# A change to a kernel

A Trainium2 kernel in raw Bass. Each change is traced through the code before it is run; then its result is given, and at the end why.

## The inputs

From the reference program:

~~~python
D_MODEL = 1024
BATCH = 1
SEQ = 256
DEPTH = 4
N_MIXERS = 3
N_A = (DEPTH + 2) // 3
N_B = (DEPTH + 1) // 3
N_C = DEPTH // 3
N_HEADS = 16
HEAD_DIM = D_MODEL // N_HEADS
D_FF = ((8 * D_MODEL // 3 + 127) // 128) * 128
ROPE_THETA = 500000.0
ROT_DIM = HEAD_DIM // 4
Q_BLOCK = 128
EPS = 1e-6
NEG = -1e30
MOBA_BLOCK = 256
MOBA_TOPK = 3
MOBA_Q_CHUNK = 32
MLA_Q_RANK = 384
MLA_KV_RANK = 256
MLA_NOPE = 64
MLA_ROPE = 32
MLA_V = 64
MLA_IN = MLA_Q_RANK + MLA_KV_RANK + MLA_ROPE
DEPTH_2 = 2
H_A = 4
DH_A = 64
W_A = H_A * 2 * DH_A
ROPE_THETA_2 = 10000.0
H_B = 8
N_B_2 = 64
W_B = H_B * N_B_2
R_W = 64
R_A = 64
R_G = 160
RWKV_LN_EPS = 64e-5
H_C = 4
DK_C = 128
DV_C = 128
W_C = H_C * DK_C
HGRN_CHUNK = 32
D_FF_2 = 2816
N_MOD = 9
P_A = 3 * W_A
P_B = 3 * W_B + R_W + R_A + R_G
P_C = 4 * W_C
P_G = 3 * D_MODEL
P_TOTAL = P_A + P_B + P_C + P_G
_drawn_inputs = setup_inputs
def setup_inputs(seed=0):
    out = dict(first_inputs(seed))
    for name, value in second_inputs(seed + 1).items():
        if name != "x":
            out[name + "_2"] = value
    return out
def setup_inputs(seed=0):
    import zlib
    import numpy as np
    out = dict(_drawn_inputs(seed))
    spreads = {}
    factors = {'norm_ffn1': 3.247,
     'norm_ffn2': 3.848,
     'mla_q_norm': 8.0,
     'mla_kv_norm': 8.0,
     'final_norm': 2.759,
     'norm_w_2': 6.021,
     'qk_norm_w_2': 22.105,
     'lambda_qk_2': 5.908,
     'subln_w_2': 200.0,
     'rwkv_w2_2': 4.087,
     'rwkv_a0_2': 8.0,
     'rwkv_k_k_2': 200.0,
     'rwkv_k_a_2': 4.399,
     'rwkv_ln_w_2': 200.0,
     'rwkv_ln_b_2': 200.0,
     'hgrn_lower_bounds_2': 8.0,
     'hgrn_norm_w_2': 37.126}
    for name, (base, spread) in spreads.items():
        noise = np.random.default_rng([zlib.crc32(name.encode()), seed]).standard_normal(out[name].shape)
        drawn = base * np.exp(spread * noise) if base else spread * noise
        out[name] = __import__('jax').numpy.asarray(drawn.astype(out[name].dtype))
    for name, factor in factors.items():
        out[name] = (out[name] * factor).astype(out[name].dtype)
    return out
~~~

## The kernel

This version passes the check below. Parts that the changes do not touch are left out, as marked.

~~~python
import math
from contextlib import ExitStack
import numpy as np
import concourse.bass as bass
from concourse import mybir
F32 = mybir.dt.float32
F32R = mybir.dt.float32r
I32 = mybir.dt.int32
ALU = mybir.AluOpType
ACT = mybir.ActivationFunctionType
AX = mybir.AxisListType
P = 128
D = 1024
KC = D // P
SEQ = 256
NT = SEQ // P
# ... lines 17 to 35 left out
H_B, N_B = 8, 64
# ... lines 37 to 44 left out
BC = W_B // P
BLK = 64
LEVELS = [1, 2, 4, 8, 16, 32, 64]
VEC_1 = {"gains": 0, "q_norm": 12 * KC, "kv_norm": 12 * KC + 3, "c": 12 * KC + 5, "index": 13 * KC + 5}
VEC_1_ROWS = 13 * KC + 5 + NT
VEC_2 = {}
# ... lines 51 to 54 left out
    VEC_2[_name] = _row
# ... lines 56 to 60 left out
def rounded(ap):
    return ap.bitcast(F32R)
# ... lines 63 to 68 left out
    def half(self, per, add=0):
# ... lines 70 to 76 left out
class Events:
    def __init__(self, sem, *names):
        self.sem, self.first, self.order = sem, {}, []
        for name, times in names:
            self.first[name] = len(self.order) + 1
            self.order += [name] * times
        self.raised = 0
    def at(self, layer, name, k=0):
        return self.sem, layer * len(self.order) + self.first[name] + k
    def next(self, name):
        assert self.order[self.raised % len(self.order)] == name, (name, self.raised)
        self.raised += 1
        return self.sem, 1
class Counts:
    def __init__(self):
        self.load = 0
# ... lines 93 to 98 left out
        self.rounded = 0
# ... lines 100 to 103 left out
        self.lin = 0
# ... lines 105 to 121 left out
        self.load = self.first = self.first + loads
# ... lines 123 to 131 left out
def program(nc, A, out):
    ctx = ExitStack()
    with ctx:
        def sb(name, shape, dt=F32):
            return ctx.enter_context(nc.sbuf_tensor(name, shape, dt))
        def sem(name):
            return ctx.enter_context(nc.semaphore(name))
        bank = [ctx.enter_context(nc.psum_tensor(f"bank{i}", [P, 512], F32)) for i in range(8)]
        proj_ps = bank[0:2]
# ... lines 141 to 148 left out
        xT = sb_whole("xT", [P, KC, SEQ])
        o_all = sb_whole("o_all", [P, KC, SEQ])
        oT = [o_all[:, i * BC:(i + 1) * BC, :] for i in range(2)]
        arena = sb_whole("arena", [P, ARENA])
# ... lines 153 to 157 left out
        xg_hi, xg_lo = sb_hybrid("xg_hi", [P, KC, SEQ]), sb_hybrid("xg_lo", [P, KC, SEQ])
# ... lines 159 to 165 left out
        o_hi = [sb_hybrid(f"o_hi{i}", [P, BC, SEQ]) for i in range(2)] + [last_o_hi]
# ... lines 167 to 183 left out
        def view(*shape):
            size = int(np.prod(shape))
            at, place[0] = place[0], place[0] + size
            assert place[0] <= ARENA, place[0]
            flat = arena[:, at:at + size]
            names = "abcd"[:len(shape)]
            return flat if len(shape) == 1 else flat.rearrange(
                f"p ({' '.join(names)}) -> p {' '.join(names)}", **dict(zip(names, shape)))
# ... lines 192 to 196 left out
        vec = sb("vec", [P, 5, P])
# ... lines 198 to 261 left out
        lows = sb("lows", [P, 6, BC])
# ... lines 263 to 274 left out
        k1, b1 = view(BC, SEQ), view(BC, SEQ)
        kr_in = view(BC, 2, P)
        k_end, b_end = view(BC, P), view(BC, P)
        v_tok = view(NT, W_B)
        w_tok, u_neg = view(W_B), view(W_B)
        assert place[0] <= ARENA
        place[0] = 0
        mats_first = view(8, 4, P)
        inv, invT, y_sb, part = ([view(4, P) for _ in range(2)] for _ in range(4))
        kb_tok = view(2, W_B)
        state = view(BC, P)
        place[0] = 9 * BC * SEQ + 3 * SEQ
        for chains in (inv, invT, y_sb, part):
            chains += [view(4, P) for _ in range(2)]
        late_mats = [x[:].rearrange("p a n -> p (a n)").rearrange("p (q k n) -> p q k n", q=4, k=4) for x in wdown]
        def mats(t, q):
            return mats_first[:, q] if t == 0 else late_mats[q // 4][:, q % 4]
        def chain_mats(u, kind):
            return mats_first[:, 4 * u:4 * u + 4, kind] if u < 2 else late_mats[u - 2][:, :, kind]
        place[0] = 0
# ... lines 295 to 301 stand in the diff
        q_raw = modrow[:, 0, :]
        f_raw = lora_w[:, 0:2, :].rearrange("p a n -> p (a n)")
        g_raw = oT[1][:].rearrange("p c s -> p (c s)")
        const_in = sem("const_in")
        x_in = sem("x_in")
# ... lines 307 to 330 left out
        ln_ev = sem("ln_ev")
# ... lines 332 to 346 left out
        rw_v = Events(sem("rwkv_vector"), ("kk_sq", 1), ("rk", 1), ("expo", 1), ("scaled", 1),
                      ("mats", 16), ("xt", 4), ("x", 4 * LV), ("un0", 1), ("state_c", 1), ("un1", 1),
                      ("ln_ss", 1), ("ln", 1), ("out", 1))
        rw_pe = Events(sem("rwkv_tensor"), ("lora", 1), ("kk_ss", 1), ("vtok", 1), ("bonus", 1), ("kb_turn", 1),
                       ("mat", 16), ("x0", 4), ("w0", 1), ("u0", 1), ("o0", 1), ("state", 1),
                       ("w1", 1), ("u1", 1), ("o1", 1))
        rw_y, rw_z = Events(sem("rwkv_y"), ("y", 4 * LV)), Events(sem("rwkv_z"), ("z", 4 * LV))
        rw_act = Events(sem("rwkv_scalar"), ("lora_in", 1), ("lora_out", 1), ("kk_norm", 1), ("vtok_c", 1),
                        ("exps", 1), ("kb_c", 1), ("x0c", 4), ("yc", 4 * LV), ("wc0", 1), ("oc0", 1),
                        ("wc1", 1), ("oc1", 1))
        rw_pool = Events(sem("rwkv_pool"), ("et", 4 * LV), ("ln_rs", 1))
        n_lv = len(LEVELS) + 1
        hg_abs, hg_ln = Events(sem("hgrn_abs"), ("abs", 1)), Events(sem("hgrn_ln"), ("ln", 1))
        hb_abs, hb_ln = Events(sem("hgrn_abs_lb"), ("abs", 1)), Events(sem("hgrn_ln_lb"), ("ln", 1))
        hg_ex = Events(sem("hgrn_exp"), ("ex", n_lv))
        hg_x = Events(sem("hgrn_x"), ("x", n_lv))
# ... lines 363 to 369 stand in the diff
        hg_in = Events(sem("hgrn_in"), ("in", 1))
        low_d, low_s = sem("low_d"), sem("low_s")
        y_ready = sem("y_ready")
        hy_hi, hy_lo, hy_read = sem("hybrid_hi"), sem("hybrid_lo"), sem("hybrid_rest_read")
        hy_in = [[sem(f"hybrid_in{odd}_{half}") for half in range(2)] for odd in range(2)]
        parts_hi = Events(sem("parts_hi"), ("x", 2), ("o0", 1), ("o1", 1), ("o2", 2), ("y", 4))
        parts_lo = Events(sem("parts_lo"), ("x", 2), ("o0", 1), ("o1", 1), ("o2", 2), ("y", 4))
# ... lines 377 to 529 left out
        def _(sp):
# ... lines 531 to 601 left out
            def gate_block(l, b, w, lo):
# ... lines 603 to 610 left out
                for half in range(2):
                    chunks = slice(half * kc // 2, (half + 1) * kc // 2)
                    sp.dma_start(dst[:, chunks], src[:, chunks, lo:lo + 512]).then_inc(hy_in[b % 2][half], DMA)
# ... lines 614 to 676 left out
        def _(pe):
# ... lines 678 to 697 left out
            def turn_x(t, scaled):
# ... lines 699 to 706 left out
                for h in range(2):
                    for c in range(BC):
                        cols = slice((BC * h + c) * P, (BC * h + c + 1) * P)
# ... lines 710 to 826 left out
            def linear(src, kc, blocks, mid=None):
                turned()
                for lo, width in blocks:
                    w = Step(n.load)
                    rhs = wproj[w.odd][:, 0:kc * width].rearrange("p (c n) -> p c n", c=kc)
                    for t in range(NT):
                        if n.lin:
                            pe.wait_ge(ln_ev, 2 * n.lin - 1 + t)
# ... lines 835 to 837 left out
            def attend(kind, mid=None):
# ... lines 839 to 904 left out
                def values(i, hd):
                    pe.wait_ge(at_ptc, i.n(2, 1 + hd))
                    if i.s >= 1 and hd == 0:
                        pe.wait_ge(at_o, i.n())
                    dv = P if kind == "diff" else DH
                    if kind == "mla":
                        v = [qkv[i.odd][:, t, 192 + P * hd + MLA_NOPE:192 + P * (hd + 1)] for t in range(NT)]
                    elif kind == "diff":
                        v = [pair_qkv(kind, i, n.pair)[:, t, 256:384] for t in range(NT)]
                    else:
                        v = [qkv[i.odd][:, t, 256 + DH * hd:256 + DH * (hd + 1)] for t in range(NT)]
                    o = aux_ps[:, 0:4 * dv].rearrange("p (h t d) -> p h t d", h=2, t=NT)
                    nc.tensor.matmul(o[:, hd, 0], probT[:, hd, 0:P], v[0], start=True, stop=True)
                    nc.tensor.matmul(o[:, hd, 1], probT[:, hd, P:2 * P], v[0], start=True, stop=False)
                    nc.tensor.matmul(o[:, hd, 1], probT[:, hd, 2 * P:3 * P], v[1], start=False,
                                     stop=True).then_inc(at_pv, 1)
# ... lines 921 to 999 left out
            def project_f(blocks, banks=proj_ps, free=False):
                for b, (lo, width) in enumerate(blocks):
                    w = Step(n.load)
                    slot = wproj[w.odd][:, 0:KC * width].rearrange("p (c n) -> p c n", c=KC)
                    for half in range(2):
                        if half == 0:
                            pe.wait_ge(w_in[w.odd], n.dmas(w, 2))
                        if not free:
                            pe.wait_ge(ln_ev, 2 * n.lin - 1 + half)
# ... lines 1009 to 1036 left out
            def token_rows(t, ps):
                w = Step(n.load)
                project(w, t, xT, wproj[w.odd][:, :].rearrange("p (c n) -> p c n", c=KC), KC, ps=ps)
                if t == NT - 1:
                    n.loaded(1, 2)
                    n.lin += 1
            def rwkv(l):
# ... lines 1044 to 1046 left out
                for c in range(BC):
                    dst = slice((c % 2) * SEQ, (c % 2 + 1) * SEQ)
                    cols = slice(c * P, (c + 1) * P)
# ... lines 1050 to 1078 left out
                pe.wait_ge(ln_ev, 2 * n.lin)
# ... lines 1080 to 1105 left out
                for u in range(4):
                    pe.wait_ge(*rw_v.at(l, "xt", u))
                    if u == 3:
                        pe.wait_ge(ln_ev, 2 * n.lin)
# ... lines 1110 to 1123 left out
                def corrections(s):
# ... lines 1125 to 1129 left out
                    for q in range(4):
                        cols = slice(q * P, (q + 1) * P)
# ... lines 1132 to 1143 left out
                for t in range(NT):
# ... lines 1145 to 1147 left out
                    for q in range(8):
                        cols = slice(q * N_B, (q + 1) * N_B)
# ... lines 1150 to 1155 left out
                    for q in range(8):
                        cols = slice(q * N_B, (q + 1) * N_B)
# ... lines 1158 to 1161 left out
                    for q in range(8):
                        cols = slice(q * N_B, (q + 1) * N_B)
# ... lines 1164 to 1170 left out
                    if t == 0:
                        for c in range(BC):
                            cols = slice(c * P, (c + 1) * P)
# ... lines 1174 to 1178 left out
            def split_linear(l, b, x, w_x, kc, mid=None):
# ... lines 1180 to 1183 left out
                def products(t, of_x, of_w, start, stop):
                    for c in range(kc):
                        if t == 0 and c % (kc // 2) == 0:
# ... lines 1187 to 1189 left out
                            elif of_w == "lo":
# ... lines 1191 to 1193 left out
                        last = nc.tensor.matmul(proj_ps[t][:, :], rounded(x_of[of_x][:, c, t * P:(t + 1) * P]),
                                                rounded(w_of[of_w][:, c, :]), start=start and c == 0,
                                                stop=stop and c == kc - 1, skip_group_check=True)
                    return last
                pe.wait_ge(ln_ev, 2 * n.lin - 1)
# ... lines 1199 to 1201 left out
                pe.wait_ge(ln_ev, 2 * n.lin)
                products(1, "hi", "lo", True, False).then_inc(hy_read, 1)
                products(1, "hi", "hi", False, False)
                if mid is not None:
                    mid()
                products(1, "lo", "hi", False, True).then_inc(proj_done, 1)
# ... lines 1208 to 1218 stand in the diff
                    last = nc.tensor.matmul(down_ps[q // 4][:, (q % 4) * P:(q % 4 + 1) * P], hk[:, c, toks],
                                            hq[:, c, toks], start=True, stop=True)
                last.then_inc(*hg_s.next("s"))
                for i in range(n_lv):
                    pe.wait_ge(*hg_x.at(l, "x", i))
                    if i >= 1:
                        pe.wait_ge(*hg_acc.at(l, "acc", i - 1))
                    x = h_x[i % 2]
                    banks = down_ps[2:4] if i % 2 == 0 else down_ps[0:2]
                    if i < len(LEVELS):
                        for q in range(8):
                            c, toks = q // 2, slice((q % 2) * P, (q % 2 + 1) * P)
                            last = nc.tensor.matmul(banks[q // 4][:, (q % 4) * P:(q % 4 + 1) * P], x[:, c, toks],
                                                    x[:, c, toks], start=True, stop=True)
                    else:
                        for c in range(BC):
# ... lines 1235 to 1251 stand in the diff
                pe.wait_ge(at_o, n.pair)
                turn(BC)
                rwkv(l)
                hgrn(l)
                def ready(name, k):
                    return {"hi": [parts_hi.at(l, name, j) for j in range(k)],
                            "lo": [parts_lo.at(l, name, j) for j in range(k)]}
                for i in range(3):
                    for h in range(2):
                        b = 4 * i + 2 * h
                        split_linear(l, b, (xg_hi, xg_lo), ready("x", 2), KC)
# ... lines 1263 to 1265 left out
                        split_linear(l, b + 1, (o_hi[i], o_lo[i]), ready(f"o{i}", 2 if i == 2 else 1), BC)
# ... lines 1267 to 1269 left out
                split_linear(l, 12, (xg_hi, x_lo), ready("y", 4), KC)
# ... lines 1271 to 1300 left out
        def _(act):
# ... lines 1302 to 1311 left out
            def round_x(t):
                for h in range(2):
                    n.rounded += 1
                    act.wait_ge(x_full, n.rounded)
                    toks = slice(t * P, (t + 1) * P)
                    nc.scalar.copy(rounded(x_hi_parts[h][:, :, toks]),
                                   xT[:, BC * h:BC * (h + 1), toks]).then_inc(x_rounded, 1)
            def round_columns(f, w, src=None, parts=range(2)):
                src = wproj[w.odd] if src is None else src
                for half in parts:
                    act.wait_ge(f_in[f.odd][half], f.half(2 * DMA, 2 * DMA))
                    cols = slice(half * BC * 512, (half + 1) * BC * 512)
                    nc.scalar.copy(rounded(wproj_hi[w.odd][:, cols]), src[:, cols]).then_inc(cols_hi, 1)
            def round_rows(f):
                act.wait_ge(d_in[f.odd], f.half(DMA, DMA))
                nc.scalar.copy(rounded(wdown_hi[f.odd][:]), wdown[f.odd][:]).then_inc(rows_rounded, 1)
            def copy_odd(kc, gain=None, bias=None, dst=xT):
                for g in range(1, (kc + 1) // 2, 2):
                    act.wait_ge(tr_odd, n.odd + 1)
                    for c in range(2 * g, min(2 * g + 2, kc)):
                        src = aux_ps[:, (c - 2 * g) * SEQ:(c - 2 * g + 1) * SEQ]
                        if gain is None:
                            last = nc.scalar.copy(dst[:, c, :], src)
                        elif bias is None:
                            last = nc.scalar.activation(dst[:, c, :], src, ACT.Copy, scale=gain(c))
                        else:
                            last = nc.scalar.activation(dst[:, c, :], src, ACT.Identity, scale=gain(c), bias=bias(c))
                    last.then_inc(ev_odd, 1)
                    n.odd += 1
                n.even += ((kc + 1) // 2 + 1) // 2
            def ffn(scaled, lead, ffn_next, final=False, besides={}):
                def step(k, st, w):
# ... lines 1344 to 1360 left out
                    nc.scalar.copy(rounded(actT_hi[st.odd][:, :]), turn_ps[:, :]).then_inc(ff_copied, 1)
# ... lines 1362 to 1386 left out
            def attend(kind):
                def evac(i, w, t):
# ... lines 1389 to 1396 left out
                    else:
                        nc.scalar.copy(pair_qkv(kind, i, n.pair)[:, t, 0:width],
                                       proj_ps[t][:, 0:width]).then_inc(at_ev, 1)
# ... lines 1400 to 1433 left out
                def copy_pt(i, hd):
# ... lines 1435 to 1437 left out
                    nc.scalar.copy(probT[:, hd, :], down_ps[2 + hd][:, 0:384]).then_inc(at_ptc, 1)
# ... lines 1439 to 1493 left out
            def mla():
                for b, (lo, width) in enumerate(MLA_BLOCKS):
                    for t in range(NT):
                        act.wait_ge(proj_done, 2 * n.load + 1 + t)
                        nc.scalar.activation(mla_c[:, t, lo:lo + width], proj_ps[t][:, 0:width], ACT.Copy,
                                             scale=rstd[:, t:t + 1]).then_inc(ln_ev, 1)
# ... lines 1500 to 1511 left out
            def keep(dst, banks, halves):
                for half in halves:
                    act.wait_ge(proj_done, 2 * n.load + 1 + half)
                    nc.scalar.copy(dst[:, half * 512:(half + 1) * 512], banks[half][:, :]).then_inc(ln_ev, 1)
# ... lines 1516 to 1518 left out
            def rwkv(l):
# ... lines 1520 to 1530 left out
                act.wait_ge(ln_ev, 2 * n.lin)
# ... lines 1532 to 1566 left out
                nc.scalar.copy(kb_tok[:, 1], down_ps[3][:, :]).then_inc(*rw_act.next("kb_c"))
                keep(g_raw, (down_ps[0], aux_ps), range(1, 2))
                y_ps = (proj_ps[0], proj_ps[1], turn_ps, aux_ps)
                for u in range(4):
                    act.wait_ge(*rw_pe.at(l, "x0", u))
                    nc.scalar.copy(inv[u].rearrange("p q n -> p (q n)"), y_ps[u][:, :]).then_inc(*rw_act.next("x0c"))
# ... lines 1573 to 1576 left out
                for t in range(NT):
                    act.wait_ge(*rw_pe.at(l, f"w{t}"))
                    nc.scalar.copy(w_tok, turn_ps[:, :]).then_inc(*rw_act.next(f"wc{t}"))
                    act.wait_ge(*rw_pe.at(l, f"o{t}"))
                    nc.scalar.copy(tok[:, t, 0:W_B], proj_ps[t][:, :]).then_inc(*rw_act.next(f"oc{t}"))
            def round_block(l, b, halves=range(2)):
                st = Step(n.load + b)
                kc = BC if b % 2 and b < 12 else KC
                if 2 < b < 12 and b % 2:
                    act.wait_ge(proj_done, 2 * (n.load + b - 2) + 2)
                for half in halves:
                    act.wait_ge(hy_in[b % 2][half], DMA * (HYB // 2 * l + b // 2 + 1))
                    chunks = slice(half * kc // 2, (half + 1) * kc // 2)
                    src = wproj[st.odd][:, 0:kc * 512].rearrange("p (c n) -> p c n", c=kc)
                    nc.scalar.copy(rounded(block_hi(b)[:, chunks, :]), src[:, chunks, :]).then_inc(hy_hi, 1)
            def hgrn(l):
                w, b_at = VEC_2["ln_w"], VEC_2["ln_b"]
                flat = "p c s -> p (c s)"
                act.wait_ge(*hg_abs.at(l, "abs"))
                nc.scalar.activation(h_t, h_t, ACT.Exp, scale=-1.0)
                act.drain()
                nc.scalar.activation(h_t, h_t, ACT.Ln, bias=1.0).then_inc(*hg_ln.next("ln"))
# ... lines 1599 to 1616 stand in the diff
                    act.drain()
                    nc.scalar.activation(h_t, h_t, ACT.Ln, bias=1.0).then_inc(*hb_ln.next("ln"))
                for i, m in enumerate(LEVELS + [P]):
                    act.wait_ge(*hg_upd.at(l, "upd", i))
                    if i >= 1:
                        act.wait_ge(*hg_x.at(l, "x", i - 1))
# ... lines 1623 to 1634 stand in the diff
            def hybrid(l):
                attend("diff")
                copy_odd(BC, lambda c: vec[:, 1 + l, VEC_2["subln"]:VEC_2["subln"] + 1], None, oT[0])
                rwkv(l)
                hgrn(l)
                for b in range(0, 12, 2):
                    for t in range(NT):
                        if t == 0:
                            act.wait_ge(ln_ev, 2 * (n.lin + b))
                        act.wait_ge(proj_done, 2 * (n.load + b) + 1 + t)
                        nc.scalar.activation(gate[:, t, :], proj_ps[t][:, :], ACT.Sigmoid).then_inc(ln_ev, 1)
                    if b == 0:
                        at = VEC_2["hnorm"]
                        for g, (ps, done, seen) in enumerate(((turn_ps, tr_even, n.even), (aux_ps, tr_odd, n.odd))):
                            act.wait_ge(done, seen + 1)
                            nc.scalar.activation(rounded(o_hi[2][:, 2 * g:2 * g + 2, :]),
                                                 ps[:, :].rearrange("p (c s) -> p c s", c=2), ACT.Copy,
                                                 scale=vec[:, 1 + l, at:at + 1]).then_inc(*parts_hi.next("o2"))
# ... lines 1653 to 1657 left out
                for g in range(4):
                    ps, done, seen = ((turn_ps, tr_even, n.even), (aux_ps, tr_odd, n.odd))[g % 2]
                    act.wait_ge(done, seen + 1 + g // 2)
                    nc.scalar.copy(rounded(xg_hi[:, 2 * g:2 * g + 2, :]),
                                   ps[:, :].rearrange("p (c s) -> p c s", c=2)).then_inc(*parts_hi.next("y"))
# ... lines 1663 to 1680 left out
            def conditioning():
                act.wait_ge(vec_ready, 1)
                nc.scalar.activation(cond[:, :], vec[:, 0, VEC_1["c"]:VEC_1["c"] + KC], ACT.Silu).then_inc(cond_ready, 1)
# ... lines 1684 to 1686 left out
            def constants():
# ... lines 1688 to 1692 left out
                nc.scalar.activation(lows[:, 3], lows[:, 3], ACT.Ln, bias=1.0).then_inc(low_s, 1)
            def bounds():
                act.wait_ge(low_d, 2)
                nc.scalar.activation(lows[:, 2], lows[:, 1], ACT.Exp).then_inc(low_s, 1)
# ... lines 1697 to 1731 left out
        def _(v):
            n = Counts()
            V = nc.vector
            def rest_of_columns(f, w, src=None, parts=range(2)):
                src = wproj[w.odd] if src is None else src
                for half in parts:
                    v.wait_ge(cols_hi, f.n(2, 1 + half))
                    cols = slice(half * BC * 512, (half + 1) * BC * 512)
                    V.tensor_tensor(rounded(wproj_lo[w.odd][:, cols]), src[:, cols], wproj_hi[w.odd][:, cols],
                                    ALU.subtract).then_inc(cols_lo, 1)
            def rest_of_rows(f):
                v.wait_ge(rows_rounded, f.n(1, 1))
                V.tensor_tensor(rounded(wdown_lo[f.odd][:]), wdown[f.odd][:], wdown_hi[f.odd][:],
                                ALU.subtract).then_inc(rows_lo, 1)
            def take_x(t, gain, split):
# ... lines 1747 to 1762 left out
                if split:
                    for h in range(2):
                        n.rounded += 1
                        v.wait_ge(x_rounded, n.rounded)
                        V.tensor_tensor(rounded(x_lo[:, BC * h:BC * (h + 1), toks]), xT[:, BC * h:BC * (h + 1), toks],
                                        x_hi_parts[h][:, :, toks], ALU.subtract).then_inc(x_split, 1)
# ... lines 1769 to 1803 left out
            def ffn(ffn_next, then, row=None, rows={}, layer=None, besides={}):
                scaled = row is not None
                def step(k, st, w):
# ... lines 1807 to 1820 left out
                    V.tensor_tensor(rounded(actT_lo[st.odd][:, :]), turn_ps[:, :], actT_hi[st.odd][:, :],
                                    ALU.subtract).then_inc(act_split, 1)
# ... lines 1823 to 1841 left out
                for t in range(NT):
# ... lines 1843 to 1846 left out
                    for h in range(2):
                        cols = slice(h * 512, (h + 1) * 512)
# ... lines 1849 to 1873 left out
            def attend(kind, layer=None):
# ... lines 1875 to 1931 left out
                def stick(i, u, hd):
# ... lines 1933 to 1941 left out
                    V.tensor_tensor(s, s, f, ALU.subtract).then_inc(sb_arg, 1)
# ... lines 1943 to 1996 left out
            def add_linear(blocks, then, gated=False):
                for lo, width in blocks:
                    for t in range(NT):
                        v.wait_ge(proj_done, 2 * n.load + 1 + t)
                        piece = hid[:, t, lo:lo + width]
                        if gated:
                            V.tensor_tensor(tok[:, t, lo:lo + width], proj_ps[t][:, 0:width],
                                            modrow[:, 1, lo:lo + width], ALU.mult).then_inc(ln_ev, 1)
                            v.drain()
                            V.tensor_tensor(piece, piece, tok[:, t, lo:lo + width], ALU.add)
                        else:
                            V.tensor_tensor(piece, piece, proj_ps[t][:, 0:width], ALU.add).then_inc(ln_ev, 1)
# ... lines 2009 to 2053 left out
            def mod_columns(l):
                V.tensor_tensor(modcol[:, l], modcol[:, l], vec[:, 3 + l, 0:MOD_ROWS], ALU.add)
                v.drain()
                cols = modcol[:, l].rearrange("p (a b) -> p a b", a=3)
                for k in (0, 2):
                    V.tensor_scalar(cols[:, k, 2 * KC:3 * KC], cols[:, k, 2 * KC:3 * KC], 0.5, None, ALU.mult)
                w = vec[:, 1 + l, VEC_2["norm_w"]:VEC_2["norm_w"] + 3 * KC].rearrange("p (a b) -> p a b", a=3)
                return V.scalar_tensor_tensor(modA[:, l], cols[:, :, KC:2 * KC], 1.0, w, ALU.add, ALU.mult)
# ... lines 2062 to 2065 left out
            def layer_scalars(l):
                mu, ka, sub = VEC_2["mu"], VEC_2["k_a"], VEC_2["subln"]
                V.tensor_scalar(one_less[:, 0:15], vec[:, 1 + l, mu:mu + 15], -1.0, 1.0, ALU.mult, ALU.add)
                V.tensor_scalar(one_less[:, 15:19], vec[:, 1 + l, ka:ka + BC], -1.0, 1.0, ALU.mult, ALU.add)
                V.tensor_scalar(vec[:, 1 + l, sub:sub + 1], vec[:, 1 + l, sub:sub + 1], 1.0 - lam_init(l), None,
# ... lines 2071 to 2076 stand in the diff
                    return vec[:, 1 + l, at:at + 1]
                for b, (lo, width) in enumerate(RWKV_BLOCKS):
                    for half in range(2):
                        n.shift += 1
                        v.wait_ge(shift_part, n.shift)
                        for q, dst in shift_places(b, half):
                            m = min(P, width - (2 * half + q) * P)
                            mu = scalars("mu", 4 * b + 2 * half + q)
                            last = V.scalar_tensor_tensor(dst[0:m, 1:SEQ], proj_ps[half][0:m, q * SEQ:(q + 1) * SEQ - 1],
                                                          mu[0:m], dst[0:m, 1:SEQ], ALU.mult, ALU.add)
                        last.then_inc(ln_ev, 1)
                    n.load += 1
                    n.lin += 1
# ... lines 2090 to 2165 left out
                for u in range(4):
                    V.tensor_tensor(invT[u], ident[:, :].unsqueeze(1).broadcast_to([P, 4, P]), invT[u],
                                    ALU.subtract).then_inc(*rw_v.next("xt"))
                for s in range(4 * LV):
# ... lines 2170 to 2176 left out
                    V.tensor_tensor(x, x, z_ps[1][:, :], ALU.subtract).then_inc(*rw_v.next("x"))
# ... lines 2178 to 2185 left out
                v.wait_ge(ln_ev, 2 * (n.lin + 2))
                f_in = f_raw.rearrange("p (c s) -> p c s", c=BC)
                V.tensor_scalar(h_t, f_in, -1.0, None, ALU.mult)
                v.drain()
                V.tensor_tensor(h_t, h_t, f_in, ALU.max).then_inc(*hg_abs.next("abs"))
# ... lines 2191 to 2195 left out
                V.tensor_scalar(ln_ss[:, :], ln_ss[:, :], 1.0 / N_B, None, ALU.mult)
                v.drain()
                V.tensor_tensor(o, o, stats[0].unsqueeze(3).broadcast_to([P, NT, H_B, N_B]), ALU.subtract)
                v.drain()
# ... lines 2200 to 2208 stand in the diff
                v.drain()
                V.tensor_tensor(oT[1][:], oT[1][:], gate[:].rearrange("p t n -> p (t n)")
                                .rearrange("p (c s) -> p c s", c=BC), ALU.add)
                v.drain()
                V.tensor_tensor(oT[1][:], oT[1][:], oT[2][:], ALU.mult).then_inc(*rw_v.next("out"))
                v.drain()
            def rest_of_block(l, b, halves=range(2)):
# ... lines 2216 to 2218 left out
                for half in halves:
                    v.wait_ge(hy_hi, 2 * (HYB * l + b) + 1 + half)
                    chunks = slice(half * kc // 2, (half + 1) * kc // 2)
                    V.tensor_tensor(rounded(rest[:, chunks, :]), raw[:, chunks, :], block_hi(b)[:, chunks, :],
                                    ALU.subtract).then_inc(hy_lo, 1)
            def hgrn(l):
# ... lines 2225 to 2242 stand in the diff
                    for c in range(BC):
                        V.tensor_scalar(hf[:, c], hf[:, c], lows[:, 0, c:c + 1], None, ALU.add)
                v.drain()
                v.sem_inc(*hg_upd.next("upd"))
                def take(i):
                    v.wait_ge(*hg_s.at(l, "s", i))
                    banks = down_ps[0:2] if i % 2 == 0 else down_ps[2:4]
                    if i == n_lv:
# ... lines 2251 to 2266 stand in the diff
                    if i >= 2:
                        v.wait_ge(*hg_s.at(l, "s", i - 1))
                    e, x, q, k = (halves(y, m) for y in (h_e, h_x[i % 2], hq, hk))
                    V.tensor_tensor(x[:, :, 1], e[:, :, 1], q[:, :, 1], ALU.mult)
                    V.tensor_tensor(x[:, :, 0], e[:, :, 0], k[:, :, 0], ALU.mult).then_inc(*hg_x.next("x"))
                    if i < len(LEVELS):
                        f, g = halves(hf, m), halves(hs, m)
                        shape = [P, BC * SEQ // (2 * m), m]
                        V.tensor_tensor(g[:, :, 0], g[:, :, 0], f[:, :, 1, m - 1:m].broadcast_to(shape), ALU.add)
                        v.drain()
# ... lines 2277 to 2282 stand in the diff
                    v.wait_ge(*parts_hi.at(l, "x", half))
                    V.tensor_tensor(rounded(xg_lo[:, chunks, :]), xT[:, chunks, :], xg_hi[:, chunks, :],
                                    ALU.subtract).then_inc(*parts_lo.next("x"))
                rest_of_block(l, 0, [0])
# ... lines 2287 to 2298 left out
                for k in range(2):
                    v.wait_ge(*parts_hi.at(l, f"o{k}"))
                    V.tensor_tensor(rounded(o_lo[k][:]), oT[k][:], o_hi[k][:], ALU.subtract).then_inc(*parts_lo.next(f"o{k}"))
                    if k == 0:
                        rest_of_block(l, 1)
                for g, (ps, copied) in enumerate(((turn_ps, ev_even), (aux_ps, ev_odd))):
                    v.wait_ge(*parts_hi.at(l, "o2", g))
                    V.scalar_tensor_tensor(rounded(o_lo[2][:, 2 * g:2 * g + 2, :]), ps[:, :].rearrange("p (c s) -> p c s", c=2),
                                           vec[:, 1 + l, VEC_2["hnorm"]:VEC_2["hnorm"] + 1],
                                           o_hi[2][:, 2 * g:2 * g + 2, :], ALU.mult,
                                           ALU.subtract).then_inc(*parts_lo.next("o2"))
# ... lines 2310 to 2314 left out
            def hybrid(l, then):
# ... lines 2316 to 2319 left out
                for i in range(3):
                    for h, (lo, width) in enumerate(WO_BLOCKS):
# ... lines 2322 to 2324 left out
                        for t in range(NT):
# ... lines 2326 to 2329 left out
                            if t == 0:
                                v.wait_ge(ln_ev, 2 * n.lin)
                            v.wait_ge(proj_done, 2 * n.load + 1 + t)
                            sum_at = tok[:, t, lo:lo + width]
                            if i == 0:
                                V.tensor_tensor(sum_at, proj_ps[t][:, :], gate[:, t, :], ALU.mult).then_inc(ln_ev, 1)
                            else:
                                V.tensor_tensor(gate[:, t, :], proj_ps[t][:, :], gate[:, t, :], ALU.mult)
                                v.drain()
                                V.tensor_tensor(sum_at, sum_at, gate[:, t, :], ALU.add).then_inc(ln_ev, 1)
# ... lines 2340 to 2346 left out
                for g in range(4):
                    ps, copied = ((turn_ps, ev_even), (aux_ps, ev_odd))[g % 2]
                    v.wait_ge(*parts_hi.at(l, "y", g))
                    V.tensor_tensor(rounded(x_lo[:, 2 * g:2 * g + 2, :]), ps[:, :].rearrange("p (c s) -> p c s", c=2),
                                    xg_hi[:, 2 * g:2 * g + 2, :], ALU.subtract).then_inc(*parts_lo.next("y"))
# ... lines 2352 to 2358 left out
            V.tensor_copy(vec[:, 0, 0:VEC_1_ROWS], turn_ps[:, 0:VEC_1_ROWS]).then_inc(vec_ready, 1)
# ... lines 2360 to 2393 left out
            def terms():
# ... lines 2395 to 2404 left out
                V.tensor_tensor(lows[:, 3], lows[:, 0], lows[:, 5], ALU.max).then_inc(low_d, 1)
            def bounds():
# ... lines 2407 to 2417 left out
                V.tensor_scalar(lows[:, 0:2], lows[:, 0:2], -1.0, None, ALU.mult).then_inc(low_d, 1)
# ... lines 2419 to 2514 left out
~~~

## The check

Each version is built for the chip and then run in the instruction-level simulator with its race detector on. The run must end, and the outputs must be finite and agree with the reference within bounds. A version can fail by a data race, a semaphore race, a deadlock, NaN or inf, wrong values, a read of memory that it has not written, or a refusal by the build. The simulator fills memory that was never written with NaN and refuses most reads of bytes that still belong to an earlier tile.

## Change 1, to the kernel above

~~~diff
--- before.py
+++ after.py
@@ -295,7 +295,7 @@
         hq, hk, hf, hs = (view(BC, SEQ) for _ in range(4))
         h_t, h_e = view(BC, SEQ), view(BC, SEQ)
         h_x = [view(BC, SEQ) for _ in range(2)]
-        h_acc = view(8, P)
+        h_part = [view(8, P), h_t.rearrange("p c s -> p (c s)").rearrange("p (q n) -> p q n", n=P)]
         h_cross = view(4, P)
         h_v, h_g = view(NT, W_C), view(NT, W_C)
         mla_c = view(NT, MLA_IN)
@@ -363,7 +363,7 @@
         hg_upd = Events(sem("hgrn_upd"), ("upd", n_lv))
         hg_acc = Events(sem("hgrn_acc"), ("acc", n_lv + 1))
         hg_s = Events(sem("hgrn_s"), ("s", n_lv + 1))
-        hg_o = Events(sem("hgrn_o"), ("o", 1))
+        hg_o = Events(sem("hgrn_o"), ("o", n_lv + 1))
         hg_oc = Events(sem("hgrn_oc"), ("oc", 1))
         hg_ss, hg_rs = Events(sem("hgrn_ss"), ("ss", 1)), Events(sem("hgrn_rs"), ("rs", 1))
         hg_out = Events(sem("hgrn_out"), ("out", 1))
@@ -1208,11 +1208,26 @@
                 n.loaded(1, 0)
                 n.lin += 1
             def hgrn(l):
+                def values(i):
+                    pe.wait_ge(*hg_acc.at(l, "acc", i))
+                    if i == 0:
+                        pe.wait_ge(ln_ev, 2 * n.lin)
+                    for t in range(NT):
+                        for c in range(BC):
+                            cols = slice(c * P, (c + 1) * P)
+                            if i < n_lv:
+                                last = nc.tensor.matmul(proj_ps[t][:, cols], h_part[i % 2][:, 2 * c + t, :], h_v[:, t, cols],
+                                                        start=(i == 0 and c == 0),
+                                                        stop=(t == 0 and i == n_lv - 1 and c == BC - 1))
+                            elif t == 1:
+                                last = nc.tensor.matmul(proj_ps[t][:, cols], h_cross[:, c, :], h_v[:, 0, cols],
+                                                        start=False, stop=(c == BC - 1))
+                    last.then_inc(*hg_o.next("o"))
                 pe.wait_ge(*rw_act.at(l, "oc1"))
-                for t in range(NT):
-                    token_rows(t, proj_ps[t])
+                token_rows(0, proj_ps[0])
                 pe.wait_ge(*rw_v.at(l, "ln"))
                 turn(BC)
+                pe.wait_ge(*hg_in.at(l, "in"))
                 pe.wait_ge(*hg_upd.at(l, "upd"))
                 for q in range(8):
                     c, toks = q // 2, slice((q % 2) * P, (q % 2 + 1) * P)
@@ -1235,17 +1250,10 @@
                             last = nc.tensor.matmul(banks[0][:, c * P:(c + 1) * P], x[:, c, 0:P], x[:, c, P:SEQ],
                                                     start=True, stop=True)
                     last.then_inc(*hg_s.next("s"))
-                pe.wait_ge(*hg_acc.at(l, "acc", n_lv))
-                pe.wait_ge(ln_ev, 2 * n.lin)
-                for t in range(NT):
-                    for c in range(BC):
-                        cols = slice(c * P, (c + 1) * P)
-                        last = nc.tensor.matmul(proj_ps[t][:, cols], h_acc[:, 2 * c + t, :], h_v[:, t, cols],
-                                                start=True, stop=(t == 0))
-                        if t == 1:
-                            last = nc.tensor.matmul(proj_ps[t][:, cols], h_cross[:, c, :], h_v[:, 0, cols],
-                                                    start=False, stop=True)
-                last.then_inc(*hg_o.next("o"))
+                    if i == 0:
+                        token_rows(1, proj_ps[1])
+                    values(i)
+                values(n_lv)
                 pe.wait_ge(*hg_oc.at(l, "oc"))
             def hybrid(l):
                 attend("diff", lambda: turn_x(1, True))
@@ -1599,18 +1607,9 @@
                 nc.scalar.activation(hk.rearrange(flat), f_raw, ACT.Sigmoid, scale=-1.0)
                 nc.scalar.activation(hq.rearrange(flat), q_raw, ACT.Silu)
                 nc.scalar.activation(h_g.rearrange("p t n -> p (t n)"), g_raw, ACT.Silu).then_inc(*hg_in.next("in"))
-                for t in range(NT):
+                def token_values(t):
                     act.wait_ge(proj_done, 2 * n.load + 1 + t)
                     nc.scalar.copy(h_v[:, t], proj_ps[t][:, :]).then_inc(ln_ev, 1)
-                n.load += 1
-                n.lin += 1
-                for half in range(2):
-                    chunks = slice(half * BC, (half + 1) * BC)
-                    nc.scalar.copy(rounded(xg_hi[:, chunks, :]), xT[:, chunks, :]).then_inc(*parts_hi.next("x"))
-                nc.scalar.copy(rounded(o_hi[0][:]), oT[0][:]).then_inc(*parts_hi.next("o0"))
-                act.drain()
-                copy_odd(BC, lambda c: vec[:, 1 + l, w + c:w + c + 1],
-                         lambda c: vec[:, 1 + l, b_at + c:b_at + c + 1], oT[1])
                 if l > 0:
                     act.wait_ge(*hb_abs.at(0, "abs"))
                     nc.scalar.activation(h_t, h_t, ACT.Exp, scale=-1.0)
@@ -1623,12 +1622,26 @@
                     e, f, g = (halves(x, m) for x in (h_e, hf, hs))
                     nc.scalar.activation(e[:, :, 1], f[:, :, 1], ACT.Exp)
                     nc.scalar.activation(e[:, :, 0], g[:, :, 0], ACT.Exp).then_inc(*hg_ex.next("ex"))
+                    if i == 0:
+                        token_values(0)
+                        act.drain()
+                        copy_odd(BC, lambda c: vec[:, 1 + l, w + c:w + c + 1],
+                                 lambda c: vec[:, 1 + l, b_at + c:b_at + c + 1], oT[1])
                     if i == 1:
+                        for half in range(2):
+                            chunks = slice(half * BC, (half + 1) * BC)
+                            nc.scalar.copy(rounded(xg_hi[:, chunks, :]), xT[:, chunks, :]).then_inc(*parts_hi.next("x"))
+                    if i == 2:
+                        token_values(1)
+                        n.load += 1
+                        n.lin += 1
+                        nc.scalar.copy(rounded(o_hi[0][:]), oT[0][:]).then_inc(*parts_hi.next("o0"))
+                    if i == 3:
                         act.wait_ge(*rw_v.at(l, "out"))
                         nc.scalar.copy(rounded(o_hi[1][:]), oT[1][:]).then_inc(*parts_hi.next("o1"))
-                    if 2 <= i < 6:
-                        round_block(l, (i - 2) // 2, [i % 2])
-                act.wait_ge(*hg_o.at(l, "o"))
+                    if i >= 4:
+                        round_block(l, (i - 4) // 2, [i % 2])
+                act.wait_ge(*hg_o.at(l, "o", n_lv))
                 for t in range(NT):
                     last = nc.scalar.copy(tok[:, t, 0:W_C], proj_ps[t][:, :])
                 last.then_inc(*hg_oc.next("oc"))
@@ -2071,6 +2084,20 @@
                                 ALU.mult)
             def modulated(l, k):
                 return modA[:, l, k, :], modcol[:, l, 3 * k * KC:3 * k * KC + KC]
+            def decays(l):
+                V.memset(hs, 0.0)
+                v.wait_ge(*hg_ln.at(l, "ln"))
+                V.scalar_tensor_tensor(hf, f_raw.rearrange("p (c s) -> p c s", c=BC), 0.0, h_t, ALU.min, ALU.subtract)
+                if l > 0:
+                    v.wait_ge(*hg_in.at(l, "in"))
+                    v.drain()
+                    for c in range(BC):
+                        V.tensor_scalar(hf[:, c], hf[:, c], lows[:, 4, c:c + 1], None, ALU.add)
+                        V.tensor_scalar(hk[:, c], hk[:, c], lows[:, 2, c:c + 1], None, ALU.mult)
+                    v.drain()
+                    V.tensor_scalar(h_t, hf, -1.0, None, ALU.mult)
+                    v.drain()
+                    V.tensor_tensor(h_t, h_t, hf, ALU.max).then_inc(*hb_abs.next("abs"))
             def rwkv(l):
                 def scalars(name, c):
                     at = VEC_2[name] + c
@@ -2200,9 +2227,14 @@
                 V.tensor_tensor(sq, o, o, ALU.mult)
                 v.drain()
                 V.tensor_reduce(stats[0], sq, AX.X, ALU.add).then_inc(*rw_v.next("ln_ss"))
+                decays(l)
                 v.wait_ge(*rw_pool.at(l, "ln_rs"))
                 V.tensor_tensor(o, o, stats[1].unsqueeze(3).broadcast_to([P, NT, H_B, N_B]), ALU.mult)\
                     .then_inc(*rw_v.next("ln"))
+            def finish_rwkv(l):
+                def scalars(name, c):
+                    at = VEC_2[name] + c
+                    return vec[:, 1 + l, at:at + 1]
                 v.wait_ge(*hg_in.at(l, "in"))
                 copy_even(BC, lambda c: scalars("ln_w", c), lambda c: scalars("ln_b", c), oT[1])
                 v.wait_ge(ev_odd, n.odd)
@@ -2225,18 +2257,7 @@
                 n.load += 4
                 n.lin += 4
                 n.gates = n.load
-                V.memset(hs, 0.0)
-                v.wait_ge(*hg_ln.at(l, "ln"))
-                V.scalar_tensor_tensor(hf, f_raw.rearrange("p (c s) -> p c s", c=BC), 0.0, h_t, ALU.min, ALU.subtract)
                 if l > 0:
-                    v.drain()
-                    for c in range(BC):
-                        V.tensor_scalar(hf[:, c], hf[:, c], lows[:, 4, c:c + 1], None, ALU.add)
-                        V.tensor_scalar(hk[:, c], hk[:, c], lows[:, 2, c:c + 1], None, ALU.mult)
-                    v.drain()
-                    V.tensor_scalar(h_t, hf, -1.0, None, ALU.mult)
-                    v.drain()
-                    V.tensor_tensor(h_t, h_t, hf, ALU.max).then_inc(*hb_abs.next("abs"))
                     v.wait_ge(*hb_ln.at(0, "ln"))
                     V.scalar_tensor_tensor(hf, hf, 0.0, h_t, ALU.max, ALU.add)
                     v.drain()
@@ -2251,16 +2272,12 @@
                         last = V.tensor_copy(h_cross.rearrange("p c n -> p (c n)"), banks[0][:, :])
                     else:
                         m = ident[:, :] if i == 0 else lvl[:, i - 1, :]
-                        v.drain()
+                        if i >= 2:
+                            v.wait_ge(*hg_o.at(l, "o", i - 2))
                         for half in range(2):
-                            dst = (h_acc if i == 0 else h_t.rearrange("p c s -> p (c s)")
-                                   .rearrange("p (q n) -> p q n", n=P))[:, 4 * half:4 * half + 4]
-                            last = V.tensor_tensor(dst, banks[half][:, :].rearrange("p (q n) -> p q n", n=P),
+                            last = V.tensor_tensor(h_part[i % 2][:, 4 * half:4 * half + 4],
+                                                   banks[half][:, :].rearrange("p (q n) -> p q n", n=P),
                                                    m.unsqueeze(1).broadcast_to([P, 4, P]), ALU.mult)
-                        if i:
-                            v.drain()
-                            last = V.tensor_tensor(h_acc, h_acc, h_t.rearrange("p c s -> p (c s)")
-                                                   .rearrange("p (q n) -> p q n", n=P), ALU.add)
                     last.then_inc(*hg_acc.next("acc"))
                 for i, m in enumerate(LEVELS + [P]):
                     v.wait_ge(*hg_ex.at(l, "ex", i))
@@ -2277,6 +2294,8 @@
                         V.tensor_tensor(f[:, :, 1], f[:, :, 1], f[:, :, 0, m - 1:m].broadcast_to(shape),
                                         ALU.add).then_inc(*hg_upd.next("upd"))
                     take(i)
+                    if i == 1:
+                        finish_rwkv(l)
                 take(n_lv)
                 for half in range(2):
                     chunks = slice(half * BC, (half + 1) * BC)
~~~

### Trace

1. Hunks in order.
 - Arena: `h_acc` becomes `h_part`, a pair; slot 1 is a view of `h_t`.
 - Events: `hg_o` grows from 1 to n_lv + 1 = 9 raises per layer.
 - Tensor `hgrn`: adds `values(i)`, accumulating in `proj_ps[0..1]` level by level; splits `token_rows`; adds a wait on `hg_in`; drops the closing loop.
 - Scalar: `token_values`, `copy_odd`, the x, o0 and o1 copies and `round_block` move into the level loop; the closing wait becomes `o` index n_lv.
 - Vector: `decays` moves before `ln`; `finish_rwkv` moves after `take(1)`; `take` writes `h_part[i % 2]` and waits on `hg_o`.

2. Space and aliases. With BC = 4 and SEQ = 256, hq to h_e occupy floats 0..6143 in 1024-float pieces, h_t being 4096..5119. h_x is 6144..8191, `h_part[0]` 8192..9215, h_cross 9216..9727 and h_v 9728..10751. `view(8, P)` is the same 1024 floats as `h_acc`, so nothing grows or shifts. The `h_t` rearrangement gives [P, 8, 128], matching.

3. Is h_t free when slot 1 is first written, at `take(1)`? Its Vector readers are the `scalar_tensor_tensor` in `decays` and, for l > 0, `V.scalar_tensor_tensor(hf, hf, 0.0, h_t, ...)`. Both precede `v.drain()` and `v.sem_inc(*hg_upd.next("upd"))`. Scalar's last h_t write raises `hb_ln` (or `hg_ln`), which Vector waited on. After that the printed loop uses h_e, hf and hs, not h_t. Slot 1 is free.

4. Accumulation flags in `values`. Per bank, `start` is true only at i = 0, c = 0. The Trainium skill's PSUM page says that first matmul clears the written-bits of the whole 2 KiB bank on its quadrants; here the output covers all 128 partitions. At i = 0, c = 1..3 find their bits clear and overwrite the old token projection. At i = 1..7 each adds. At i = 8 only t = 1 runs, with h_cross and h_v of token block 0, as the old code did. Bank 0 stops at i = 7, c = 3; bank 1 at i = 8, c = 3. One start and one stop per bank, and columns are disjoint. Does the group check object to c = 1 without its own start? `skip_group_check=True` appears in `split_linear` and not here. What the check tests is not printed and the Trainium skill does not say, so this remains a residual risk; one open group per bank is what the flags describe.

5. Does anything else write those banks between? `token_rows(1, proj_ps[1])` runs after level 0's products and before `values(0)`; level products go to `down_ps`. The turn uses `turn_ps` and `aux_ps`. Nothing else enters.

6. Evacuation before overwriting. `values(0)` waits `ln_ev` at `2 * n.lin`, after `token_rows(1)` raised `n.lin`. That value needs both `token_values(0)` and `token_values(1)`, the latter in Scalar's trip i = 2. The same wait orders h_v. Could it be a cycle? Scalar's trip 2 needs upd 2 and x 1. Vector's trip 1 raises x 1 and upd 2 before `take(1)`, having waited for ex 1. None requires `values(0)`. `take(1)` needs s 1, raised before `token_rows(1)`. Scalar trip 2 then sees `proj_done` from both token rows. No cycle at the start.

7. `finish_rwkv` inside Vector trip 1 waits for hg_in, the even transposes and `ev_odd`. The tensor engine's `turn(BC)` came before level 0; Scalar's `copy_odd` sits in trip 0 and needs only that turn. It raises `out`, which Scalar awaits in trip 3. Scalar's trip 2 does not need it. Closed by position.

8. Middle trip, i = 4. Vector waits ex 4 and s 3, writes x and upd 5, then takes s 4 and waits `hg_o.at(l, "o", 2)`. The tensor engine raises s 4 in trip 3, after values(2), so that wait is already reachable. It protects slot 0, last read by values(2). Tensor trip 4 waits x 4 and acc 3, writes s 5 into `down_ps[2:4]`, last read by take(3), then values(4) awaits acc 4.

9. Last trip: i = 7 is m = 128; its product goes to `down_ps[0]` as s 8. `take(7)` reads s 7 in `down_ps[2:4]`, waits o 5, fills slot 1. `take(8)` copies s 8 to h_cross and raises acc 8; values(8) follows and raises o 8. Acc and o both total nine, matching their Events. Scalar's wait on o index 8 covers both banks, since matmuls complete in program order by the tensor engine page.

10. `decays` moved early: hs is 3072..4095 and hf 2048..3071, under the old `mats_first`. The statistics just before it read `o`; the line tying them to oc1 is left out. oc1 follows the tensor engine's o1, the last rwkv product. If `o` is that token output, the reading itself requires oc1. The buffer behind `sq` is not printed. Stated inputs: f_raw and h_t, the latter behind `hg_ln`. For l > 0 the hk scaling has its own `hg_in` wait. Scalar reaches hg_in without any `ln`, so `decays` cannot block itself.

11. For l = 0, Vector no longer waits hg_in before reading hq and hk at trip 0. It waits ex 0, which Scalar issues after the hg_in instruction; the PSUM page calls the Scalar queue strict FIFO, and ex 0 itself waits for upd 0. Is that completion, not only issue order? FIFO speaks of the queue. A second chain helps: x 0 is followed by `take(0)`, but that comes after the read, so it does not help. What does help is ex 0 being two activations behind h_g, with its semaphore raised on completion of an in-order engine. This is the thinnest spot in synchronisation. The tensor engine has an explicit `hg_in` wait before hk and hq.

12. oT[1] is also g_raw. Scalar's h_g read precedes `act.drain()` and `copy_odd`; Vector's `copy_even` follows hg_in. The drain still stands in the moved lines.

13. Moved Scalar work: parts_hi is raised x, x in trip 1, o0 in trip 2, o1 in trip 3, matching the declared order. `n.load` and `n.lin` rise in trip 2, before `round_block` at i = 4..7, giving blocks 0, 0, 1, 1 with halves 0, 1, 0, 1. Vector's matching waits come after the takes. The SP waits that fill those slots are left out.

14. Removed drains in `take`: they ordered Vector's h_acc addition, which is gone. Each h_part write goes to the tensor engine through acc. Two PSUM inputs never meet in one Vector instruction: the mask is ident or lvl in SBUF. Decay updates keep their own drain.

15. Weighing. Sums are the old ones reordered in fp32, so values should agree. Remaining doubts are the group check and the ex 0 ordering for l = 0; neither is a shown fault. The riskiest new access is `values(0)` overwriting `proj_ps`, closed by `pe.wait_ge(ln_ev, 2 * n.lin)`. The forecast is a pass.

Verdict before the run: it passes the check (chance of passing: 75 in 100).

### Result

The version passed the check. It also gave the right result on a Trainium2 chip.

## Why change 1 passed

A near version failed with a data race:

~~~text
RaceCondition: Single-core race (core 0)
READ(arena) without proper synchronization with prior op WRITE(arena) which is Activation instruction #1215, but this READ is only synchronized with Activation instructions through #1213.
Prior Instruction I-19246 : ACT Activation out=[dt.float32@arena_set:[[20224, 128], [1, 1024]]] in=[dt.float32@modrow_set:[[3072, 128], [1, 1024]], 0, 1, 0] func=ActivationFunctionType.Silu 
[cut]
~~~

From that version to this one:

~~~diff
--- before.py
+++ after.py
@@ -1218,8 +1218,9 @@
                             if i < n_lv:
                                 last = nc.tensor.matmul(proj_ps[t][:, cols], h_part[i % 2][:, 2 * c + t, :], h_v[:, t, cols],
-                                                        start=(i == 0), stop=(t == 0 and i == n_lv - 1))
+                                                        start=(i == 0 and c == 0),
+                                                        stop=(t == 0 and i == n_lv - 1 and c == BC - 1))
                             elif t == 1:
                                 last = nc.tensor.matmul(proj_ps[t][:, cols], h_cross[:, c, :], h_v[:, 0, cols],
-                                                        start=False, stop=True)
+                                                        start=False, stop=(c == BC - 1))
                     last.then_inc(*hg_o.next("o"))
                 pe.wait_ge(*rw_act.at(l, "oc1"))
@@ -1227,4 +1228,5 @@
                 pe.wait_ge(*rw_v.at(l, "ln"))
                 turn(BC)
+                pe.wait_ge(*hg_in.at(l, "in"))
                 pe.wait_ge(*hg_upd.at(l, "upd"))
                 for q in range(8):
~~~

The easiest place to break was the first tensor products on `hk` and `hq` in layer 0. In the starting kernel `v.wait_ge(*hg_in.at(l, "in"))` stood in Vector's `rwkv`, ahead of the decays and the first `hg_upd`, so the tensor engine's wait on `hg_upd` implied `hg_in`. The change moves that wait into `finish_rwkv`, after `take(1)`. For l = 0 `hg_upd` then implies only `hg_ln`; for l > 0 `decays` waits on `hg_in` itself.

The near version lacked `pe.wait_ge(*hg_in.at(l, "in"))`. The message's write is the Silu from modrow, 1024 wide at the arena's start: `hq`. The reader was ordered only through #1213. That fits the Ln, followed by `hk` and `hq` (#1215); the reader is likely the first `hk`, `hq` matmul, since the text is cut. The rule, from the message: a read on another engine needs a wait that covers the write. The added line supplies it.

The first hunk guards a second risk. With `start=(i == 0)` each c would clear the bank's written-bits, by the PSUM page, so level 1 would overwrite columns c = 0..2; that fault alone was not run. `start=(i == 0 and c == 0)` clears once.

The trace in hindsight. The forecast was right. Step 11 decides it: the "explicit `hg_in` wait before hk and hq" is the line whose absence raced, though the step dwells on Vector and never says that `hg_upd` stopped implying `hg_in`. Step 4 closes the flags.

Step 1 is false: "o1 copies and `round_block` move into the level loop"; both were already inside it, at `i == 1` and `2 <= i < 6`. Step 3 is false: "Its Vector readers are" omits the max in `decays` and the one in `rwkv`, both before `hg_upd`, so harmless. Step 11's "A second chain helps" is false too, and the same sentence takes it back with "so it does not help".

The pass settles step 4's doubt about the group check and step 11's ex 0 ordering. Step 10 rested on left-out lines for `o` and `sq`, step 13 for the SP waits.

To carry over. When a wait moves later on one engine, list the other engines that reached that event only through this engine's later increments, layer by layer, and check that each has its own wait.
